# A change to a kernel

A Trainium2 kernel in Tile. Each change is traced through the code before it is run; then its result is given, and at the end why.

## The inputs

From the reference program:

~~~python
D_MODEL = 1024
BATCH = 1
SEQ = 256
DEPTH = 2
DEC_BATCH = 1
DEC_SEQ = 256
PAST_LEN = 128
GRID_W = 64
HEAD_DIM = 64
A_HEADS = D_MODEL // 256
A_V_DIM = 2 * HEAD_DIM
A_WIDTH = A_HEADS * A_V_DIM
B_HEADS = D_MODEL // 128
B_WIDTH = B_HEADS * HEAD_DIM
AB_IN = 3 * A_WIDTH + 3 * B_WIDTH
C_HEADS = D_MODEL // HEAD_DIM
C_KV_HEADS = C_HEADS // 4
C_GROUP = C_HEADS // C_KV_HEADS
C_IN = (C_HEADS + 2 * C_KV_HEADS) * HEAD_DIM
ROPE_AXIS_DIM = HEAD_DIM // 2
ROPE_THETA = 10000.0
NA_ROWS_MAX = 8
NA_COLS = 16
Q_BLOCK = 128
D_FF = 2816
NORM_EPS = 1e-6
N_EVEN = (DEPTH + 1) // 2
N_ODD = DEPTH // 2
kernel_name = 'hybrid_diff_na_axial_gqa_macaron_encoder'
_drawn_inputs = setup_inputs
def setup_inputs(seed: int = 0) -> dict:
    key = jax.random.key(seed)
    keys = jax.random.split(key, 32)
    def nrm(i, shape, scale):
        return scale * jax.random.normal(keys[i], shape, jnp.float32)
    def gain(i, shape):
        return 1.0 + 0.02 * jax.random.normal(keys[i], shape, jnp.float32)
    return {
        'x_prompt': nrm(0, (BATCH, SEQ, D_MODEL), 1.0),
        'x_sample': nrm(1, (DEC_BATCH, DEC_SEQ, D_MODEL), 1.0),
        'ffn1_norm': gain(2, (DEPTH, D_MODEL)),
        'ffn1_w_gate': nrm(3, (DEPTH, D_MODEL, D_FF), D_MODEL ** -0.5),
        'ffn1_w_up': nrm(4, (DEPTH, D_MODEL, D_FF), D_MODEL ** -0.5),
        'ffn1_w_down': nrm(5, (DEPTH, D_FF, D_MODEL), D_FF ** -0.5),
        'mix_norm': gain(6, (DEPTH, D_MODEL)),
        'ab_w_in': nrm(7, (N_EVEN, D_MODEL, AB_IN), D_MODEL ** -0.5),
        'ab_w_out': nrm(8, (N_EVEN, A_WIDTH + B_WIDTH, D_MODEL), (A_WIDTH + B_WIDTH) ** -0.5),
        'a_q_norm': gain(9, (N_EVEN, HEAD_DIM)),
        'a_k_norm': gain(10, (N_EVEN, HEAD_DIM)),
        'a_lambda_q1': nrm(11, (N_EVEN, HEAD_DIM), 0.1),
        'a_lambda_k1': nrm(12, (N_EVEN, HEAD_DIM), 0.1),
        'a_lambda_q2': nrm(13, (N_EVEN, HEAD_DIM), 0.1),
        'a_lambda_k2': nrm(14, (N_EVEN, HEAD_DIM), 0.1),
        'a_sub_norm': gain(15, (N_EVEN, A_V_DIM)),
        'b_q_norm': gain(16, (N_EVEN, HEAD_DIM)),
        'b_k_norm': gain(17, (N_EVEN, HEAD_DIM)),
        'b_rpb': nrm(18, (N_EVEN, B_HEADS, 2 * NA_ROWS_MAX - 1, 2 * NA_COLS - 1), 0.1),
        'c_w_in': nrm(19, (N_ODD, D_MODEL, C_IN), D_MODEL ** -0.5),
        'c_w_out': nrm(20, (N_ODD, C_HEADS * HEAD_DIM, D_MODEL), (C_HEADS * HEAD_DIM) ** -0.5),
        'c_q_norm': gain(21, (N_ODD, HEAD_DIM)),
        'c_k_norm': gain(22, (N_ODD, HEAD_DIM)),
        'ffn2_norm': gain(23, (DEPTH, D_MODEL)),
        'ffn2_w_gate': nrm(24, (DEPTH, D_MODEL, D_FF), D_MODEL ** -0.5),
        'ffn2_w_up': nrm(25, (DEPTH, D_MODEL, D_FF), D_MODEL ** -0.5),
        'ffn2_w_down': nrm(26, (DEPTH, D_FF, D_MODEL), D_FF ** -0.5),
        'final_norm': gain(27, (DEPTH, D_MODEL)),
    }
def setup_inputs(seed=0):
    import zlib
    import numpy as np
    out = dict(_drawn_inputs(seed))
    spreads = {}
    factors = {'ffn1_norm': 3.925,
     'mix_norm': 2.742,
     'a_q_norm': 4.968,
     'a_k_norm': 4.824,
     'a_lambda_k2': 2.714,
     'a_sub_norm': 5.149,
     'b_q_norm': 8.0,
     'b_k_norm': 8.0,
     'b_rpb': 4.661,
     'c_q_norm': 8.0,
     'c_k_norm': 8.0,
     'ffn2_norm': 5.307}
    for name, (base, spread) in spreads.items():
        noise = np.random.default_rng([zlib.crc32(name.encode()), seed]).standard_normal(out[name].shape)
        drawn = base * np.exp(spread * noise) if base else spread * noise
        out[name] = __import__('jax').numpy.asarray(drawn.astype(out[name].dtype))
    for name, factor in factors.items():
        out[name] = (out[name] * factor).astype(out[name].dtype)
    return out
~~~

## The kernel

This version passes the check below. Parts that the changes do not touch are left out, as marked.

~~~python
import math
from contextlib import ExitStack
import concourse.bass as bass
import concourse.tile as tile
from concourse import mybir
from concourse._compat import with_exitstack
F32 = mybir.dt.float32
F32R = mybir.dt.float32r
AF = mybir.ActivationFunctionType
ALU = mybir.AluOpType
AX = mybir.AxisListType
PSUM = bass.MemoryType.PSUM
P = 128
D = 1024
KC = D // P
T = 512
DFF = 2816
NFC = DFF // P
NH = 2
HF = NFC // NH
EPS = 1e-6
LAMBDA_INIT = 0.8 - 0.6 * math.exp(-0.3 * 0)
STAGES = 6
CST = {}
# ... lines 25 to 29 left out
NCST = _n
NPER = CST["lam"][0]
SIGNAL = 0.13
BANKS = {"acc": 3, "sc": 2, "tr": 2, "pv": 1}
class Clock:
    def __init__(self):
        self.t = {"pe": 0.0, "act": 0.0, "dve": 0.0, "pool": 0.0}
        self.at = {}
        self.used = {}
        self.rings = {}
    def spans(self, ap):
        pitch = max(ap.ap[0][0], 1)
        lo = ap.offset % pitch
        hi = lo + sum(st * (n - 1) for st, n in ap.ap[1:])
        name = ap.tensor.name
        return [(name, b) for b in range(lo // 128, hi // 128 + 1)]
    def ready(self, *waits):
        t = 0.0
        for w in waits:
            if isinstance(w, tuple):
                key, n = w
                last = self.rings.get(key, [])[-BANKS[key]:]
                last = last[:max(0, n - (BANKS[key] - len(last)))]
                t = max([t] + [self.used.get(name, 0.0) for name in last])
            else:
                t = max([t] + [self.at.get(k, (0.0, None))[0] for k in self.spans(w)])
        return t
    def alloc(self, t, key, bufs):
        ring = self.rings.setdefault(key, [])
        name = t.tensor.name
        if len(ring) >= bufs:
            self.at[name, "slot"] = (self.used.get(ring[-bufs], 0.0), None)
        ring.append(name)
        return t
    def issue(self, eng, cost, outs, ins):
        start = self.t[eng]
        for ap in outs + ins:
            for k in self.spans(ap) + [(ap.tensor.name, "slot")]:
# ... lines 68 to 77 left out
class Engine:
    def __init__(self, clock, name, eng):
        self.clock = clock
        self.name = name
        self.eng = eng
    def cost(self, op, out, ins, kw):
# ... lines 84 to 96 left out
        if op == "tensor_scalar":
            return 0.07 + 0.06 * (len(ins) > 1) + n / (960 if psum else 1920)
        return 0.07 + 0.06 * (op == "scalar_tensor_tensor") + n / 960
    def __getattr__(self, op):
        f = getattr(self.eng, op)
        def call(*args, **kw):
            outs = [args[0]] + ([kw["accum_out"]] if "accum_out" in kw else [])
            ins = [a for a in args[1:] if hasattr(a, "tensor")]
            ins += [a for k, a in kw.items() if hasattr(a, "tensor") and k != "accum_out"]
            size = ins[0] if op == "tensor_reduce" else args[0]
            self.clock.issue(self.name, self.cost(op, size, ins, kw), outs, ins)
            return f(*args, **kw)
        return call
class WeightStream:
    def __init__(self, nc, A, V, clock, raw_pool, pool, pieces):
        self.nc = nc
        self.A = A
        self.V = V
        self.clock = clock
        self.raw_pool = raw_pool
        self.pool = pool
        self.pieces = pieces
        self.raw = {}
        self.ready = {}
        self.n_dma = 0
        self.n_split = 0
        self.n_use = 0
        self.col = 0
    def load_to(self, i):
        while self.n_dma <= min(i, len(self.pieces) - 1):
            src = self.pieces[self.n_dma]
            n = src.shape[1]
            t = self.raw_pool.tile([P, 2048], F32, tag="raw", name=f"raw{self.n_dma}")
            self.nc.sync.dma_start(t[:, :n], src)
            self.raw[self.n_dma] = (t, n)
            self.n_dma += 1
    def load_parts(self, n):
        src = self.pieces[0].rearrange("p (g k f) -> p g k f", g=2, k=n)
        t = self.raw_pool.tile([P, 2048], F32, tag="raw", name="raw0")
        self.raw[0] = (t, 2048)
        self.n_dma = 1
        for i in range(n):
            self.nc.sync.dma_start(t.rearrange("p (g k f) -> p g k f", g=2, k=n)[:, :, i], src[:, :, i])
            yield
    def split_part(self, n, i):
        t, _ = self.raw[0]
        if i == 0:
            hi = self.clock.alloc(self.pool.tile([P, 2048], F32R, tag="wh", name="wh0"), "wh", 3)
            lo = self.clock.alloc(self.pool.tile([P, 2048], F32R, tag="wl", name="wl0"), "wl", 3)
            self.ready[0] = (hi, lo)
            self.n_split = 1
        t, hi, lo = [a.rearrange("p (g k f) -> p g k f", g=2, k=n)[:, :, i] for a in (t, *self.ready[0])]
        self.A.activation(hi, t, AF.Copy)
        self.V.tensor_tensor(lo, t, hi.bitcast(F32), ALU.subtract)
    def split_some(self, i, cols):
        if self.n_split > min(i, len(self.pieces) - 1):
            return False
        k = self.n_split
        self.load_to(k)
        t, n = self.raw[k]
        if self.col == 0:
            hi = self.clock.alloc(self.pool.tile([P, 2048], F32R, tag="wh", name=f"wh{k}"), "wh", 3)
            lo = self.clock.alloc(self.pool.tile([P, 2048], F32R, tag="wl", name=f"wl{k}"), "wl", 3)
            self.ready[k] = (hi, lo)
        hi, lo = self.ready[k]
        c = slice(self.col, min(self.col + cols, n))
        self.A.activation(hi[:, c], t[:, c], AF.Copy)
        self.V.tensor_tensor(lo[:, c], t[:, c], hi[:, c].bitcast(F32), ALU.subtract)
        self.col += cols
        if self.col >= n:
            self.col = 0
            self.n_split += 1
            del self.raw[k]
        return True
    def pump(self, i, slices):
        parts = 0
        if self.n_split <= self.n_use:
            parts = -(-(2048 - self.col) // 512)
        if parts >= slices - 2 or max(self.clock.t["act"], self.clock.t["dve"]) <= self.clock.t["pe"]:
            self.split_some(i, 512)
    def split_to(self, i):
        while self.split_some(i, 2048):
            pass
    def next(self, ahead=2):
        i = self.n_use
        self.n_use += 1
        self.split_to(i + ahead)
        self.load_to(i + 4)
        return self.ready.pop(i)
@with_exitstack
def hybrid_trunk_kernel(ctx, tc, x, cst, wgu1, wd1, wgu2, wd2, win_ab, wout_ab, win_c, wout_c, ali, nab, y):
    nc = tc.nc
    clock = Clock()
    V = Engine(clock, "dve", nc.vector)
    A = Engine(clock, "act", nc.scalar)
    G = Engine(clock, "pool", nc.gpsimd)
    PE = Engine(clock, "pe", nc.tensor)
    per = ctx.enter_context(tc.tile_pool(name="per", bufs=1))
    rawp = ctx.enter_context(tc.tile_pool(name="rawp", bufs=2))
    wp = ctx.enter_context(tc.tile_pool(name="wp", bufs=3))
    sm = ctx.enter_context(tc.tile_pool(name="sm", bufs=4))
    acc_p = ctx.enter_context(tc.tile_pool(name="acc_p", bufs=BANKS["acc"], space=PSUM))
    sc_p = ctx.enter_context(tc.tile_pool(name="sc_p", bufs=BANKS["sc"], space=PSUM))
    tr_p = ctx.enter_context(tc.tile_pool(name="tr_p", bufs=BANKS["tr"], space=PSUM))
    pv_p = ctx.enter_context(tc.tile_pool(name="pv_p", bufs=BANKS["pv"], space=PSUM))
    ctx.enter_context(tc.manual_schedule())
    def acc(name):
        return clock.alloc(acc_p.tile([P, T], F32, tag="acc", name=name), "acc", BANKS["acc"])
    def trp(name):
        return clock.alloc(tr_p.tile([P, T], F32, tag="tr", name=name), "tr", BANKS["tr"])
    def scp(name):
        return clock.alloc(sc_p.tile([P, T], F32, tag="sc", name=name), "sc", BANKS["sc"])
    def pvp(name):
        return clock.alloc(pv_p.tile([P, T], F32, tag="pv", name=name), "pv", BANKS["pv"])
    def small(w, name):
        return sm.tile([P, 8], F32, tag=name, name=name)[:, :w]
    pieces = []
    for l in range(2):
        for h in range(NH):
            pieces += [wgu1[l, h * HF + f] for f in range(HF)]
            pieces += [wd1[l, h, d] for d in range(KC)]
        if l == 0:
# ... lines 219 to 221 left out
        for h in range(NH):
            pieces += [wgu2[l, h * HF + f] for f in range(HF)]
            pieces += [wd2[l, h, d] for d in range(KC)]
    ws = WeightStream(nc, A, V, clock, rawp, wp, pieces)
    cs = per.tile([P, NPER], F32, name="cs")
    nc.sync.dma_start(cs, cst[:, :NPER])
    X = per.tile([P, KC, T], F32, name="X")
    first = ws.load_parts(KC // 2)
    for c in range(KC):
        nc.sync.dma_start(X[:, c, :], x[c])
        if c % 2 == 0:
            next(first)
    ws.load_to(1)
    def C(name, a=0, b=None):
        o, w = CST[name]
        return cs[:, o + a:o + (w if b is None else b)]
    ident = C("ident")
    def gain(norm, l, c):
        j = (norm * 2 + l) * KC + c
        return C("gain", j, j + 1)
    ones = per.tile([P, P], F32, name="ones")
    V.memset(ones, 1.0)
    mhalf = per.tile([P, 16], F32, name="mhalf")
    V.memset(mhalf, -0.5)
    A.activation(small(1, "nm"), ones[:, 0:1], AF.Silu)
    warm = pvp("warm")
    for _ in range(11):
        PE.matmul(warm[:, :P], lhsT=ones, rhs=ones, start=True, stop=True)
    def pow_rsqrt(out, var):
        G.tensor_tensor(out, var, mhalf[:, :out.shape[1]], ALU.pow)
    class Norm:
        def __init__(self, gains, finals=None):
            self.gains = gains
            self.finals = finals
        def feed(self, c):
            self.feed_split(c)
            self.feed_squares(c, V)
        def feed_split(self, c):
            if c == 0:
                self.hi = per.tile([P, KC, T], F32R, tag="xh", name="xh")
                self.lo = per.tile([P, KC, T], F32R, tag="xl", name="xl")
                self.sums = [per.tile([P, T], F32, tag=f"sum{i}", name=f"sum{i}")
                             for i in range(1 if self.finals is None else 2)]
            g = self.gains[c]
            A.activation(self.hi[:, c], X[:, c], AF.Identity, scale=g)
            V.scalar_tensor_tensor(self.lo[:, c], in0=X[:, c], scalar=g, in1=self.hi[:, c].bitcast(F32),
                                   op0=ALU.mult, op1=ALU.subtract)
        def feed_squares(self, c, adder, tag="sq"):
            for i, s in enumerate(self.sums):
                sc = 1.0 if i == 0 else self.finals[c]
                if c == 0:
                    A.activation(s, X[:, c], AF.Square, scale=sc)
                else:
                    q = per.tile([P, T], F32, tag=tag, name="sq")
                    A.activation(q, X[:, c], AF.Square, scale=sc)
                    adder.tensor_tensor(s, s, q, ALU.add)
        def stats(self):
            ps = pvp("stat")
            n = len(self.sums)
            for i, s in enumerate(self.sums):
                for j in range(4):
                    PE.matmul(ps[:, 4 * i + j:4 * i + j + 1], lhsT=s[:, j * P:(j + 1) * P], rhs=ones[:, 0:1],
                              start=True, stop=True)
            m = small(4, "m")
            V.tensor_scalar(m, ps[:, 0:4], 1.0 / D, EPS, op0=ALU.mult, op1=ALU.add)
            self.r = per.tile([P, 4], F32, tag="r", name="r")
            pow_rsqrt(self.r, m)
            self.s = self.r
            if n == 2:
                r2 = small(4, "r2")
                V.tensor_tensor(r2, self.r, self.r, ALU.mult)
                m2 = small(4, "m2")
                V.scalar_tensor_tensor(m2, in0=ps[:, 4:8], scalar=1.0 / D, in1=r2, op0=ALU.mult, op1=ALU.mult)
                m3 = small(4, "m3")
                V.tensor_scalar(m3, m2, 1.0, EPS, op0=ALU.mult, op1=ALU.add)
                q2 = small(4, "q2")
                pow_rsqrt(q2, m3)
                self.s = per.tile([P, 4], F32, tag="s", name="s")
                V.tensor_tensor(self.s, q2, self.r, ALU.mult)
        def spread(self, r, pool, tag):
            return self.spread_done(self.spread_start(r), pool, tag)
        def spread_start(self, r):
            dg = per.tile([P, 4, P], F32, tag="sq", name="dg")
            V.tensor_tensor(dg, ident.unsqueeze(1).to_broadcast([P, 4, P]),
                            r.unsqueeze(2).to_broadcast([P, 4, P]), ALU.mult)
            return dg
        def spread_done(self, dg, pool, tag):
            ps = pvp("bc")
            PE.matmul(ps, lhsT=ones, rhs=dg.rearrange("p a b -> p (a b)"), start=True, stop=True)
            out = pool.tile([P, T], F32, tag=tag, name=tag, bufs=1)
            V.tensor_copy(out, ps)
            return out
    def product(ps, terms, first=True, last=True):
        n = len(terms)
        for i, (wh, wl, xh, xl) in enumerate(terms):
            PE.matmul(ps, lhsT=wh, rhs=xh, start=(first and i == 0), stop=False)
            PE.matmul(ps, lhsT=wh, rhs=xl, start=False, stop=False)
            PE.matmul(ps, lhsT=wl, rhs=xh, start=False, stop=(last and i == n - 1))
    def product_t(ps, terms, first=True, last=True):
        n = len(terms)
        for i, (xh, xl, wh, wl) in enumerate(terms):
            PE.matmul(ps, lhsT=xh, rhs=wh, start=(first and i == 0), stop=False)
            PE.matmul(ps, lhsT=xh, rhs=wl, start=False, stop=False)
            PE.matmul(ps, lhsT=xl, rhs=wh, start=False, stop=(last and i == n - 1))
    def ffn(norm, nxt, boundary=None, start=False):
        with tc.tile_pool(name="ffn", bufs=2, reuse_waits="tile") as fp:
            S = None
            for h in range(NH):
                acts = []
                held = []
                for f in range(HF):
                    begin = h == 0 and f == 0
                    wh, wl = ws.next(0 if start and h == 0 and f < 2 else 1 if begin else 2)
                    wh = wh.rearrange("p (g k f) -> p g k f", g=2, k=KC)
                    wl = wl.rearrange("p (g k f) -> p g k f", g=2, k=KC)
                    pss = [acc("gu"), acc("gu")] if begin else []
                    held.append(pss)
                    order = [(g, k) for g in range(2) for k in range(KC)]
                    if begin and start:
                        order = [(g, k) for k in range(KC) for g in range(2)]
                    for g, k in order:
                        if len(pss) <= g:
                            pss.append(acc("gu"))
                        product(pss[g], [(wh[:, g, k], wl[:, g, k], norm.hi[:, k], norm.lo[:, k])], k == 0, k == KC - 1)
                        if h == 0 and (f, g, k) == ((1, 0, 2) if start else (0, 0, KC - 1)):
                            norm.stats()
                            if start:
                                ws.split_some(2, 1024)
                            dg = norm.spread_start(norm.s)
                            if start:
                                ws.split_some(2, 1024)
                        spread = h == 0 and (f, g, k) == ((1, 0, 5) if start else (0, 1, KC - 1))
                        if spread:
                            S = norm.spread_done(dg, fp, "S")
                        if S is None or not (spread or (g, k) == (1, KC - 1)):
                            continue
                        gate, up = held.pop(0)
                        gs = fp.tile([P, T], F32, tag="gs", name="gs")
                        V.tensor_tensor(gs, gate, S, ALU.mult)
                        sg = fp.tile([P, T], F32, tag="sg", name="sg")
                        A.activation(sg, gs, AF.Silu)
                        us = fp.tile([P, T], F32, tag="us", name="us")
                        V.tensor_tensor(us, up, S, ALU.mult)
                        a32 = fp.tile([P, T], F32, tag="a32", name="a32")
                        V.tensor_tensor(a32, sg, us, ALU.mult)
                        ah = fp.tile([P, T], F32R, tag="ah", name="ah", bufs=HF + 3)
                        al = fp.tile([P, T], F32R, tag="al", name="al", bufs=HF + 3)
                        A.activation(ah, a32, AF.Copy)
                        V.tensor_tensor(al, a32, ah.bitcast(F32), ALU.subtract)
                        acts.append((ah, al))
                    if start and h == 0 and f == 1:
                        ws.split_to(3)
                    elif begin and not start:
                        ws.split_to(ws.n_use + 1)
                    if boundary is not None and h == 0:
                        if f == 0:
                            dg = norm.spread_start(norm.r)
                        if f == 1:
                            R = norm.spread_done(dg, fp, "R")
                        if 2 <= f < 2 + KC:
                            c = f - 2
                            V.scalar_tensor_tensor(X[:, c], in0=X[:, c], scalar=boundary[c], in1=R,
                                                   op0=ALU.mult, op1=ALU.mult)
                if h == NH - 1 and isinstance(nxt, Last):
                    nxt.pool = fp
                    down_last(acts, nxt)
                    break
                for d in range(KC):
                    wh, wl = ws.next()
                    wh = wh[:, :HF * P].rearrange("p (f d) -> p f d", f=HF)
                    wl = wl[:, :HF * P].rearrange("p (f d) -> p f d", f=HF)
                    ps = acc("dn")
                    product(ps, [(wh[:, f], wl[:, f], acts[f][0], acts[f][1]) for f in range(HF)])
                    V.scalar_tensor_tensor(X[:, d], in0=ps, scalar=0.5, in1=X[:, d], op0=ALU.mult, op1=ALU.add)
                    if h == NH - 1:
                        nxt.feed(d)
    class Last:
        def __init__(self, gains):
            self.gains = gains
            self.sq = {}
            self.s = per.tile([P, T], F32, tag="sum0", name="lsum")
        def feed(self, d):
            if d == 0:
                A.activation(self.s, X[:, d], AF.Square)
            else:
                q = per.tile([P, T], F32, tag="sq", name="sq")
                A.activation(q, X[:, d], AF.Square)
                V.tensor_tensor(self.s, self.s, q, ALU.add)
            A.activation(X[:, d], X[:, d], AF.Identity, scale=self.gains[d])
        def part(self, d, cols):
            if d not in self.sq:
                self.sq[d] = per.tile([P, T], F32, tag=("sq", "sum1")[d % 2], name="sq")
            A.activation(self.sq[d][:, cols], X[:, d, cols], AF.Square)
            A.activation(X[:, d, cols], X[:, d, cols], AF.Identity, scale=self.gains[d])
        def stats(self, cols):
            n = (cols.stop - cols.start) // P
            terms = [self.s] + [self.sq[d] for d in sorted(self.sq)]
            ps = pvp("stat")
            for j in range(n):
                for i, q in enumerate(terms):
                    PE.matmul(ps[:, j:j + 1], lhsT=q[:, cols.start + j * P:cols.start + (j + 1) * P], rhs=ones[:, 0:1],
                              start=(i == 0), stop=(i == len(terms) - 1))
            m = small(n, "m")
            V.tensor_scalar(m, ps[:, :n], 1.0 / D, EPS, op0=ALU.mult, op1=ALU.add)
            r = small(n, "r2")
            pow_rsqrt(r, m)
            self.dg = self.pool.tile([P, 4, P], F32, tag="gs", name="dg")[:, :n]
            V.tensor_tensor(self.dg, ident.unsqueeze(1).to_broadcast([P, n, P]),
                            r.unsqueeze(2).to_broadcast([P, n, P]), ALU.mult)
        def spread(self, cols):
            n = cols.stop - cols.start
            ps = pvp("bc")[:, :n]
            PE.matmul(ps, lhsT=ones, rhs=self.dg.rearrange("p a b -> p (a b)"), start=True, stop=True)
            return ps
        def put(self, cols, R, groups):
            n = cols.stop - cols.start
            for eng, c0, c1 in groups:
                eng.tensor_tensor(X[:, c0:c1, cols], X[:, c0:c1, cols],
                                  R.unsqueeze(1).to_broadcast([P, c1 - c0, n]), ALU.mult)
                nc.sync.dma_start(y[c0:c1, :, cols].rearrange("c p t -> p c t"), X[:, c0:c1, cols])
    def down_last(acts, last):
        def weights():
            w = ws.next()
            return [a[:, :HF * P].rearrange("p (f d) -> p f d", f=HF) for a in w]
        def term(w, f, cols):
            return [(w[0][:, f], w[1][:, f], acts[f][0][:, cols], acts[f][1][:, cols])]
        def add(d, ps, cols):
            V.scalar_tensor_tensor(X[:, d, cols], in0=ps, scalar=0.5, in1=X[:, d, cols], op0=ALU.mult, op1=ALU.add)
        every = slice(0, T)
        for d in range(KC - 2):
            w = weights()
            ps = acc("dn")
            for f in range(HF):
                product(ps, term(w, f, every), f == 0, f == HF - 1)
            add(d, ps, every)
            last.feed(d)
        w = [weights(), weights()]
        halves = [slice(0, 256), slice(256, T)]
        for cols in halves:
            for j in range(2):
                ps = acc("dn")[:, :256]
                for f in range(HF):
                    product(ps, term(w[j], f, cols), f == 0, f == HF - 1)
                    if cols is halves[1] and (j, f) == (0, 3):
                        last.stats(halves[0])
                add(KC - 2 + j, ps, cols)
                last.part(KC - 2 + j, cols)
                if cols is halves[1] and j == 0:
                    last.put(halves[0], last.spread(halves[0]), [(V, c, c + 2) for c in range(0, KC, 2)])
        last.stats(halves[1])
        last.put(halves[1], last.spread(halves[1]), [(V, c, c + 2) for c in range(0, KC, 2)])
    class Interleave:
        def __init__(self, **buffers):
            self.free = buffers
            self.tasks = []
        def take(self, *names):
            for n in names:
                self.free[n] -= 1
                assert self.free[n] >= 0, n
        def give(self, *names):
            for n in names:
                self.free[n] += 1
        def add(self, gen):
            t = [gen, None, None, None]
            self.tasks.append(t)
            self.run(t)
        def run(self, t):
            r = next(t[0], None)
            if r is None:
                self.tasks.remove(t)
            else:
                t[1:] = r
        def can(self, t):
            return all(self.free[n] > 0 for n in t[2])
        def step(self, force=False):
            for t in [t for t in self.tasks if not t[3]]:
                if self.can(t) and clock.ready(*t[1]) <= max(clock.t["dve"], clock.t["pe"]) + 0.3:
                    self.run(t)
            able = [t for t in self.tasks if self.can(t)]
            for t in able:
                if t[3] and clock.ready(*t[1]) <= clock.t["pe"] + 0.1:
                    self.run(t)
                    return True
            if force:
                assert able, "no task can run"
                self.run(min(able, key=lambda t: clock.ready(*t[1])))
                return True
            return False
        def need(self, name):
            while self.free[name] <= 0:
                self.step(True)
    def in_proj_group(norm, w, req, stats, il):
        wh, wl = w
        wh = wh.rearrange("p (k n) -> p k n", k=KC)
        wl = wl.rearrange("p (k n) -> p k n", k=KC)
        il.need("acc")
        ps = acc("ip")
        for j in range(2):
            t = 2 * req + j
            cols = slice(t * P, (t + 1) * P)
            for k in range(KC):
                product_t(ps[:, j * 256:(j + 1) * 256], [(norm.hi[:, k, cols], norm.lo[:, k, cols], wh[:, k], wl[:, k])],
                          k == 0, k == KC - 1)
                if k % 4 == 3:
                    ws.pump(ws.n_use + 1, 8 - (4 * req + 2 * j + k // 4))
                    if not (j == 1 and k == KC - 1):
                        il.step()
        if stats:
            norm.stats()
        return ps
    def out_proj(merged, nxt, il, korder):
        class Out:
            def __init__(self, d, w):
                self.d = d
                self.w = [a.rearrange("p (d k n) -> p d k n", d=2, k=KC) for a in w]
                self.ps = None
                self.left = list(korder)
            def bank(self):
                if not il.tasks:
                    return True
                return il.free["acc"] > 0 and clock.ready(("acc", 1)) <= clock.t["pe"]
            def some(self, n):
                done = 0
                while done < n and self.left and merged.ready(self.left[0]) and (self.ps is not None or self.bank()):
                    k = self.left.pop(0)
                    if self.ps is None:
                        il.need("acc")
                        il.take("acc")
                        self.ps = acc("op")
                    wh, wl = self.w
                    j = self.d % 2
                    product(self.ps, [(wh[:, j, k], wl[:, j, k], merged.hi[:, k], merged.lo[:, k])],
                            k == korder[0], not self.left)
                    done += 1
                if done and not self.left:
                    il.give("acc")
                    V.tensor_tensor(X[:, self.d], self.ps, X[:, self.d], ALU.add)
                    nxt.feed(self.d)
                return done
# ... lines 561 to 563 left out
        while il.tasks:
            ws.pump(ws.n_use, 100)
            if not il.step():
# ... lines 567 to 569 left out
                else:
                    il.step(True)
        ws.split_to(ws.n_use)
        for i, o in enumerate(outs):
            o.some(KC)
            if i == 1:
# ... lines 576 to 581 left out
    def put_split(h, l, ps, scale=None):
        if scale is None:
            A.activation(h, ps, AF.Copy)
            V.tensor_tensor(l, ps, h.bitcast(F32), ALU.subtract)
        else:
            A.activation(h, ps, AF.Identity, scale=scale)
            V.scalar_tensor_tensor(l, in0=ps, scalar=scale, in1=h.bitcast(F32), op0=ALU.mult, op1=ALU.subtract)
    class Merged:
        def __init__(self, pool, il):
            self.il = il
            self.hi = pool.tile([P, KC, T], F32R, name="mh", bufs=1)
            self.lo = pool.tile([P, KC, T], F32R, name="ml", bufs=1)
            self.have = set()
        def ready(self, c):
            if not {(c, 0), (c, 1)} <= self.have:
                return False
            return not self.il.tasks or clock.ready(self.lo[:, c]) <= clock.t["pe"] + 0.1
        def put(self, c, req, ps, scale=None):
            cols = slice(req * 256, (req + 1) * 256)
            self.have.add((c, req))
            put_split(self.hi[:, c, cols], self.lo[:, c, cols], ps, scale)
    def scores(il, q, k, pool, bias, scale=None):
        sc = [scp("sc") for _ in range(2)]
        for qt in range(2):
            for j in range(2):
# ... lines 607 to 610 left out
        e = pool.tile([P, 2, 2, 256], F32, tag="e", name="e")
        nm = small(4, "nm")
        sums = small(4, "sums")
        for j in range(2):
            if bias is None:
                V.tensor_reduce(nm[:, 2 * j:2 * j + 2], sc[j].rearrange("p (a k) -> p a k", a=2), AX.X,
                                ALU.max, negate=True)
                V.tensor_tensor(nm[:, 2 * j:2 * j + 2], nm[:, 2 * j:2 * j + 2], scale[:, j], ALU.mult)
            for qt in range(2):
                i = 2 * j + qt
                s = sc[j][:, qt * 256:(qt + 1) * 256]
                if bias is None:
                    A.activation(e[:, j, qt], s, AF.Exp, bias=nm[:, i:i + 1], scale=scale[:, j, qt:qt + 1],
                                 accum_out=sums[:, i:i + 1])
                else:
                    V.tensor_tensor_reduce(e[:, j, qt], s, bias(j, qt), -1.0, 3.0e38, op0=ALU.add, op1=ALU.min,
                                           accum_out=nm[:, i:i + 1])
                    A.activation(e[:, j, qt], e[:, j, qt], AF.Exp, bias=nm[:, i:i + 1], scale=-1.0,
                                 accum_out=sums[:, i:i + 1])
        return e, sums
    def inverse(sums):
        rec = small(4, "rec")
        V.reciprocal(rec, sums)
        return rec
    def evacuate(out, ps):
        if clock.t["act"] <= clock.t["dve"]:
            A.activation(out, ps, AF.Copy)
        else:
            V.tensor_copy(out, ps)
    def transpose_probs(p, pool):
        tp = trp("pt")
        for kt in range(2):
            for qt in range(2):
                PE.transpose(tp[:, kt * 256 + qt * P:kt * 256 + (qt + 1) * P], p[:, qt, kt * P:(kt + 1) * P], ident)
        return tp
    def pair_unit(il, e, sums, pool, pt_bufs, values, put, needs=()):
        yield [sums], [], False
        rec = inverse(sums)
        for j in range(2):
            for qt in range(2):
                i = 2 * j + qt
                V.tensor_scalar(e[:, j, qt], e[:, j, qt], rec[:, i:i + 1], None, op0=ALU.mult)
        yield [e, ("tr", 2)], ["PT2"], True
        pts = []
        il.take("PT2")
        for j in range(2):
            tp = transpose_probs(e[:, j], pool)
            pt = pool.tile([P, 2, 256], F32, tag="PT", name="PT", bufs=pt_bufs)
            evacuate(pt.rearrange("p a b -> p (a b)"), tp)
            pts.append(pt)
        il.give("e")
        yield pts + [("pv", 1)], ["pv", *needs], True
        pv = pvp("pv")
        for kt in range(2):
            for j in range(2):
                PE.matmul(pv[64 * j:64 * j + 64, :256], lhsT=values(kt, j), rhs=pts[j][:, kt], start=(kt == 0),
                          stop=(kt == 1), skip_group_check=True)
        il.give("PT2")
        put(pv[:, :256])
    def head_norms(norm, ps, req):
        sq = per.tile([P, T], F32, tag="sq", name="hsq")
        for j in range(2):
            t = 2 * req + j
            cols = slice(j * 256, (j + 1) * 256)
            A.activation(sq[:, cols], ps[:, cols], AF.Square, scale=norm.r[:, t:t + 1])
        yield [sq], [], False
        ss = small(8, "ss")
        V.tensor_reduce(ss, sq.rearrange("p (a d) -> p a d", d=64), AX.X, ALU.add)
        ms = small(8, "ms")
        V.tensor_scalar(ms, ss, 1.0 / 64, EPS, op0=ALU.mult, op1=ALU.add)
        rs = small(8, "rs")
        pow_rsqrt(rs, ms)
        return rs
    def scaled(norm, rs, req):
        out = small(8, "rt")
        V.tensor_tensor(out.rearrange("p (t a) -> p t a", t=2), rs.rearrange("p (t a) -> p t a", t=2),
                        norm.r[:, 2 * req:2 * req + 2].unsqueeze(2).to_broadcast([P, 2, 4]), ALU.mult)
        return out
    def mixer_ab(norm, nxt):
        with tc.tile_pool(name="ab", bufs=2, reuse_waits="tile") as ap:
            il = Interleave(acc=3, T=2, qkT=2, e=2, PT=8, PT2=4, o=2, pv=1, va0=0, va1=0)
            merged = Merged(ap, il)
            V_ = {}
            tabs = {}
            lamc = per.tile([P, T], F32, tag="sq", name="lamc")[:, :256]
            nc.sync.dma_start(lamc, cst[:, NPER:NPER + 256])
            lamp = ap.tile([P, 2, 64], F32, tag="o", name="lamp", bufs=2)
            lamv = lamc.rearrange("p (a b d) -> p a b d", a=2, b=2)
            V.tensor_tensor(lamp, lamv[:, :, 0], lamv[:, :, 1], ALU.mult)
            lams = ap.tile([P, 2], F32, name="lams", bufs=1)
            V.tensor_reduce(lams, lamp, AX.X, ALU.add)
            lame = ap.tile([P, 2], F32, name="lame", bufs=1)
            A.activation(lame, lams, AF.Exp)
            coef = ap.tile([P, 4], F32, name="coef", bufs=1)
            V.memset(coef, 1.0)
            nl = ap.tile([P, 1], F32, name="nl", bufs=1)
            V.tensor_tensor(nl, lame[:, 1:2], lame[:, 0:1], ALU.subtract)
            for i in (2, 3):
                V.tensor_scalar(coef[:, i:i + 1], nl, 1.0, -LAMBDA_INIT, op0=ALU.mult, op1=ALU.add)
            asub = ap.tile([P, 1], F32, name="asub", bufs=1)
            V.tensor_scalar(asub, C("asub"), 1.0 - LAMBDA_INIT, None, op0=ALU.mult)
            qk = ap.tile([P, 4], F32, name="qkg", bufs=1)
# ... lines 713 to 715 left out
            def load_tab(key, src):
                t = ap.tile([P, 2, 256], F32, tag="tab", name="tab", bufs=4)
                nc.sync.dma_start(t, src)
                tabs[key] = t
            def v_group(ps, req, half, name):
                if name not in V_:
                    V_[name] = ap.tile([P, 4, 512], F32, tag="V", name=name, bufs=1)
                for j in range(2):
                    t = 2 * req + j
                    A.activation(V_[name][:, t, half * 256:(half + 1) * 256], ps[:, j * 256:(j + 1) * 256],
                                 AF.Identity, scale=norm.r[:, t:t + 1])
            def qk_prepare(ps, req, gq, unit):
                il.take("acc")
                rs = yield from head_norms(norm, ps, req)
                yield [rs], ["T"], False
                il.take("T")
                il.give("acc")
                rs = scaled(norm, rs, req)
                tt = ap.tile([P, 512], F32, tag="T", name="T")
                V.tensor_tensor(tt.rearrange("p (a d) -> p a d", d=64), ps.rearrange("p (a d) -> p a d", d=64),
                                rs.unsqueeze(2).to_broadcast([P, 8, 64]), ALU.mult)
                yield [tt, ("tr", 1)], ["qkT"], True
                il.take("qkT")
                tp = trp("qkt")
                for j in range(2):
                    for b in range(2):
                        PE.transpose(tp[:, b * 256 + j * P:b * 256 + (j + 1) * P],
                                     tt[:, j * 256 + b * P:j * 256 + (b + 1) * P], ident)
                qkh = ap.tile([P, 2, 256], F32R, tag="qkh", name="qkh", bufs=2)
                qkl = ap.tile([P, 2, 256], F32R, tag="qkl", name="qkl", bufs=2)
                for b in range(2):
                    put_split(qkh[:, b], qkl[:, b], tp[:, b * 256:(b + 1) * 256], qk[:, gq + b:gq + b + 1])
                il.give("T")
                yield [qkl, ("sc", 2)], ["e"], True
                yield from unit((qkh[:, 0], qkl[:, 0]), (qkh[:, 1], qkl[:, 1]), req)
            def na_unit(hp):
                def run(q, k, req):
                    e, sums = scores(il, q, k, ap, lambda j, qt: tabs["n", 2 * hp + j][:, qt])
                    il.give("qkT")
                    yield from pair_unit(
                        il, e, sums, ap, 8,
                        lambda kt, j: V_["vb"][:, 2 * req + kt, (2 * hp + j) * 64:(2 * hp + j + 1) * 64],
                        lambda ps: merged.put(4 + hp, req, ps))
                return run
            def diff_unit(h):
                def run(q, k, req):
                    e, sums = scores(il, q, k, ap, lambda j, qt: tabs["d", h][:, qt])
                    il.give("qkT")
                    yield [sums], [], False
                    cf = small(4, "cf")
                    V.tensor_tensor(cf, inverse(sums), coef, ALU.mult)
                    for qt in range(2):
                        V.tensor_scalar(e[:, 1, qt], e[:, 1, qt], cf[:, 2 + qt:3 + qt], None, op0=ALU.mult)
                        V.scalar_tensor_tensor(e[:, 0, qt], in0=e[:, 0, qt], scalar=cf[:, qt:qt + 1],
                                               in1=e[:, 1, qt], op0=ALU.mult, op1=ALU.add)
                    yield [e, ("tr", 1)], ["PT"], True
                    il.take("PT")
                    tp = transpose_probs(e[:, 0], ap)
                    pt = ap.tile([P, 2, 256], F32, tag="PT", name="PT", bufs=8)
                    evacuate(pt.rearrange("p a b -> p (a b)"), tp)
                    il.give("e")
                    yield [pt, ("pv", 1)], ["o", "pv", f"va{req}"], True
                    il.take("o", "pv")
                    pv = pvp("pv")
                    for qt in range(2):
                        for kt in range(2):
                            PE.matmul(pv[:, qt * P:(qt + 1) * P], lhsT=pt[:, kt, qt * P:(qt + 1) * P],
                                      rhs=V_["va"][:, 2 * req + kt, h * P:(h + 1) * P],
                                      start=(kt == 0), stop=(kt == 1))
                    il.give("PT")
                    ss = small(2, "oss")
                    o = ap.tile([P, 2, P], F32, tag="o", name="o", bufs=2)
                    for qt in range(2):
                        A.activation(o[:, qt], pv[:, qt * P:(qt + 1) * P], AF.Square, accum_out=ss[:, qt:qt + 1])
                    ms = small(2, "oms")
                    V.tensor_scalar(ms, ss, 1.0 / P, EPS, op0=ALU.mult, op1=ALU.add)
                    rs = small(2, "ors")
# ... lines 793 to 827 left out
    def mixer_c(norm, nxt):
        with tc.tile_pool(name="cc", bufs=2, reuse_waits="tile") as ap:
            il = Interleave(acc=3, T=2, qT=2, e=2, PT2=2, pv=1, k0=0, k1=0, v0=0, v1=0)
            merged = Merged(ap, il)
            vt = ap.tile([P, 4, 256], F32, name="cv", bufs=1)
            kTh = ap.tile([P, 4, T], F32R, name="kTh", bufs=1)
            kTl = ap.tile([P, 4, T], F32R, name="kTl", bufs=1)
            rope = {}
            o0, o1 = CST["cq"][0], NCST
            ropec = ap.tile([P, o1 - o0], F32, name="ropec", bufs=1)
            nc.sync.dma_start(ropec, cst[:, o0:o1])
            def RC(name):
                o, w = CST[name]
                return ropec[:, o - o0:o - o0 + w]
            for nm in ("cq", "ck"):
                rc = ap.tile([P, 2, 64], F32, name=nm + "c", bufs=1)
                rsn = ap.tile([P, 2, 64], F32, name=nm + "s", bufs=1)
# ... lines 845 to 849 left out
            def roped(ps, req, nm, buffer):
# ... lines 851 to 856 left out
                a = ap.tile([P, 512], F32, tag="ra", name="ra")
                b = ap.tile([P, 512], F32, tag="rb", name="rb", bufs=1)
# ... lines 859 to 869 left out
            def k_prepare(ps, req):
                a, rs = yield from roped(ps, req, "ck", "e")
                kd = ap.tile([P, 2, 4, 2, 64], F32, tag="e", name="kd")
# ... lines 873 to 887 left out
            def q_prepare(ps, req, kv):
# ... lines 889 to 896 left out
                qTh = ap.tile([P, 2, 256], F32R, tag="qTh", name="qTh", bufs=2)
                qTl = ap.tile([P, 2, 256], F32R, tag="qTl", name="qTl", bufs=2)
# ... lines 899 to 904 left out
            def unit(q, b, req, kv, rs):
                e, sums = scores(il, q, [a[:, kv, req * 256:(req + 1) * 256] for a in (kTh, kTl)], ap, None,
                                 rs.rearrange("p (q b j) -> p b j q", q=2, b=2)[:, b])
                if b == 1:
                    il.give("qT")
                yield from pair_unit(il, e, sums, ap, 4,
                                     lambda kt, j: vt[:, 2 * req + kt, kv * 64:(kv + 1) * 64],
                                     lambda ps: merged.put(2 * kv + b, req, ps), [f"v{req}"])
# ... lines 913 to 928 left out
    def gains(norm, l):
        return [gain(norm, l, c) for c in range(KC)]
    comb = per.tile([P, KC], F32, name="comb")
# ... lines 932 to 966 left out
def kernel(**inputs):
# ... lines 968 to 974 left out
    def gate_up(g, u):
        w = np.stack([g, u], 1).reshape(2, 2, KC, P, NFC, P)
        return con(w.transpose(0, 4, 3, 1, 2, 5)).reshape(2, NFC, P, 2 * KC * P)
    def down(w):
        w = w.reshape(2, NH, HF, P, KC, P)
        return con(w.transpose(0, 1, 4, 3, 2, 5)).reshape(2, NH, KC, P, HF * P)
    def in_proj(w, cols):
        w = w[:, cols].reshape(KC, P, -1, 256)
        return con(w.transpose(2, 1, 0, 3)).reshape(-1, P, KC * 256)
    def out_proj(w):
        w = w.reshape(KC, P, 4, 2, P)
        return con(w.transpose(2, 1, 3, 0, 4)).reshape(4, P, 2 * KC * P)
# ... lines 987 to 1011 left out
    cos = np.tile(np.cos(ang).astype(f32).reshape(256, 1, 32), (1, 2, 1)).reshape(256, 64)
    sn = np.sin(ang).astype(f32).reshape(256, 32)
    sin = np.concatenate([-sn, sn], 1)
    def tok(t):
        return con(t.reshape(2, P, 64).transpose(1, 0, 2)).reshape(P, 128)
    def rows(v):
        return np.broadcast_to(v[None, :], (P, v.shape[0]))
# ... lines 1019 to 1021 left out
    parts = {
# ... lines 1023 to 1025 left out
        "qk": np.stack([np.tile(a[k][0], 2) for k in ("a_q_norm", "a_k_norm", "b_q_norm", "b_k_norm")], 1),
# ... lines 1027 to 1040 left out
    args = [nc.dram_tensor(k, v.shape, F32, kind="ExternalInput").ap() for k, v in arrays.items()]
    args.append(nc.dram_tensor("y", (KC, P, T), F32, kind="ExternalOutput").ap())
# ... lines 1043 to 1048 left out
~~~

## The check

Each version is built for the chip and then run in the instruction-level simulator with its race detector on. The run must end, and the outputs must be finite and agree with the reference within bounds. A version can fail by a data race, a semaphore race, a deadlock, NaN or inf, wrong values, a read of memory that it has not written, or a refusal by the build. The simulator fills memory that was never written with NaN and refuses most reads of bytes that still belong to an earlier tile. Tile gives a tile its slot at its first write; tiles of one tag take their slots in the order in which the code first writes them, while other ready work may be reordered; a deadlock over slots is found when the kernel is built. The race detector takes semaphore waits and drains, with what follows from them, as order. Queue order serves between TensorE's matmuls and transposes, except in the row-tile case below; on another engine it does not order a compute instruction's write after an earlier compute instruction's read, whatever the distance. It also counts as data races, when nothing orders them, two engines on one PSUM bank and 32-partition quadrant, reads included; two matmuls from different row tiles of one tiling mode into one bank and quadrant; and two Pool instructions in which different Q7 cores both read or both write the same 16 partitions, the cores being counted from each operand's start partition. A wait on an engine's compute instruction covers its earlier compute instructions. Most reads of SBUF or PSUM bytes last written under another tensor's name are refused, padding included.

## Change 1, to the kernel above

~~~diff
--- before.py
+++ after.py
@@ -413,32 +413,34 @@
                 self.sq[d] = per.tile([P, T], F32, tag=("sq", "sum1")[d % 2], name="sq")
             A.activation(self.sq[d][:, cols], X[:, d, cols], AF.Square)
             A.activation(X[:, d, cols], X[:, d, cols], AF.Identity, scale=self.gains[d])
-        def stats(self, cols):
+        def sums(self, cols, terms):
             n = (cols.stop - cols.start) // P
-            terms = [self.s] + [self.sq[d] for d in sorted(self.sq)]
-            ps = pvp("stat")
-            for j in range(n):
-                for i, q in enumerate(terms):
-                    PE.matmul(ps[:, j:j + 1], lhsT=q[:, cols.start + j * P:cols.start + (j + 1) * P], rhs=ones[:, 0:1],
-                              start=(i == 0), stop=(i == len(terms) - 1))
+            if self.s in terms:
+                self.ps = pvp("stat")
+            for q in terms:
+                for j in range(n):
+                    PE.matmul(self.ps[:, j:j + 1], lhsT=q[:, cols.start + j * P:cols.start + (j + 1) * P],
+                              rhs=ones[:, 0:1], start=(q is self.s), stop=(q is self.sq[KC - 1]), skip_group_check=True)
+        def mean(self, cols):
+            n = (cols.stop - cols.start) // P
             m = small(n, "m")
-            V.tensor_scalar(m, ps[:, :n], 1.0 / D, EPS, op0=ALU.mult, op1=ALU.add)
-            r = small(n, "r2")
-            pow_rsqrt(r, m)
+            V.tensor_scalar(m, self.ps[:, :n], 1.0 / D, EPS, op0=ALU.mult, op1=ALU.add)
+            self.r = small(n, "r2")
+            pow_rsqrt(self.r, m)
+        def spread_start(self, cols):
+            n = (cols.stop - cols.start) // P
             self.dg = self.pool.tile([P, 4, P], F32, tag="gs", name="dg")[:, :n]
             V.tensor_tensor(self.dg, ident.unsqueeze(1).to_broadcast([P, n, P]),
-                            r.unsqueeze(2).to_broadcast([P, n, P]), ALU.mult)
+                            self.r.unsqueeze(2).to_broadcast([P, n, P]), ALU.mult)
         def spread(self, cols):
             n = cols.stop - cols.start
-            ps = pvp("bc")[:, :n]
-            PE.matmul(ps, lhsT=ones, rhs=self.dg.rearrange("p a b -> p (a b)"), start=True, stop=True)
-            return ps
-        def put(self, cols, R, groups):
+            self.R = pvp("bc")[:, :n]
+            PE.matmul(self.R, lhsT=ones, rhs=self.dg.rearrange("p a b -> p (a b)"), start=True, stop=True)
+        def put(self, cols, c0, c1):
             n = cols.stop - cols.start
-            for eng, c0, c1 in groups:
-                eng.tensor_tensor(X[:, c0:c1, cols], X[:, c0:c1, cols],
-                                  R.unsqueeze(1).to_broadcast([P, c1 - c0, n]), ALU.mult)
-                nc.sync.dma_start(y[c0:c1, :, cols].rearrange("c p t -> p c t"), X[:, c0:c1, cols])
+            V.tensor_tensor(X[:, c0:c1, cols], X[:, c0:c1, cols],
+                            self.R.unsqueeze(1).to_broadcast([P, c1 - c0, n]), ALU.mult)
+            nc.sync.dma_start(y[c0:c1, :, cols].rearrange("c p t -> p c t"), X[:, c0:c1, cols])
     def down_last(acts, last):
         def weights():
             w = ws.next()
@@ -456,20 +458,29 @@
             add(d, ps, every)
             last.feed(d)
         w = [weights(), weights()]
-        halves = [slice(0, 256), slice(256, T)]
-        for cols in halves:
+        a, b, c = slice(0, 256), slice(256, 384), slice(384, T)
+        after = {
+            (b, 0, 7): [(last.sums, a, "all"), (last.mean, a), (last.spread_start, a)],
+            (b, 1, 10): [(last.spread, a), (last.put, a, 0, 2), (last.put, a, 2, 4)],
+            (c, 0, 5): [(last.sums, b, "all"), (last.mean, b), (last.put, a, 4, 6), (last.spread_start, b)],
+            (c, 0, 10): [(last.put, a, 6, 8)],
+            (c, 1, 6): [(last.spread, b), (last.sums, c, "early")],
+            (c, 1, 10): [(last.put, b, 0, 4), (last.sums, c, "late"), (last.mean, c), (last.put, b, 4, 8),
+                         (last.spread_start, c), (last.spread, c), (last.put, c, 0, 4), (last.put, c, 4, 8)],
+        }
+        for cols in (a, b, c):
             for j in range(2):
-                ps = acc("dn")[:, :256]
+                ps = acc("dn")[:, :cols.stop - cols.start]
                 for f in range(HF):
                     product(ps, term(w[j], f, cols), f == 0, f == HF - 1)
-                    if cols is halves[1] and (j, f) == (0, 3):
-                        last.stats(halves[0])
-                add(KC - 2 + j, ps, cols)
-                last.part(KC - 2 + j, cols)
-                if cols is halves[1] and j == 0:
-                    last.put(halves[0], last.spread(halves[0]), [(V, c, c + 2) for c in range(0, KC, 2)])
-        last.stats(halves[1])
-        last.put(halves[1], last.spread(halves[1]), [(V, c, c + 2) for c in range(0, KC, 2)])
+                    if f == HF - 1:
+                        add(KC - 2 + j, ps, cols)
+                        last.part(KC - 2 + j, cols)
+                    for do, *args in after.get((cols, j, f), []):
+                        if do == last.sums:
+                            q = [last.s, last.sq[KC - 2], last.sq[KC - 1]] if args[1] != "early" else [last.s, last.sq[KC - 2]]
+                            args[1] = q[2:] if args[1] == "late" else q
+                        do(*args)
     class Interleave:
         def __init__(self, **buffers):
             self.free = buffers
~~~

### Trace

1. Hunks in the diff's order.
 - `stats(cols)` becomes `sums(cols, terms)` and `mean(cols)`. The PSUM tile (pool `pv_p`, tag "pv", 1 buffer) is now kept in `self.ps`. The loops are swapped, with terms outside and token columns `j` inside.
 - `spread_start` builds `dg` (tag "gs", 2 buffers) from `self.r` (tag "r2", 4 buffers).
 - `spread` keeps the second "pv" tile in `self.R`. `put` handles one channel range on V, with a DMA from `X` to `y`.
 - `down_last`: token ranges are a = 0:256, b = 256:384, c = 384:512. A table `after` issues the pieces between products. `acc` slices are 256, 128 and 128 wide.

2. Python side of the table. Keys such as `(b, 0, 7)` hold slices, whose hashing depends on the interpreter version; the page does not show it, so nothing is rested on that. `for do, *args` makes `args` a list, so `args[1] = ...` is legal. For "all", `q` is [s, sq6, sq7]. For "early" it is [s, sq6]. For "late" the else value is three terms and `q[2:]` leaves [sq7]. `if self.s in terms` is true for "all" and "early", so a new `ps` is taken there, and "late" continues the "early" one. HF = 22 / 2 = 11, so f = 10 is the last trip and `add` and `part` precede the table entry there.

3. Are the new reads written first? `sums(a)` at (b, 0, 7) reads `sq[6][:, a]` and `sq[7][:, a]`, which both `last.part` calls of range a wrote. `sums(b)` at (c, 0, 5) follows both parts of b. `sums(c, "early")` at (c, 1, 6) needs `sq[6][:, c]`, written at (c, 0, 10). "late" at (c, 1, 10) needs `sq[7][:, c]`, written by `part(7, c)` just above it. `self.s` was complete after `last.feed(5)`. No unwritten bytes are read here.

4. The stationary slices: for a, n = 2 and j covers 0:128 and 128:256; for b, n = 1 with 256:384; for c, n = 1 with 384:512. `dg[:, :n]` flattens to n*128 columns, equal to the width of `self.R`. Every matmul output in `sums`, in `spread` and over the ranges a, b and c is at most 256 columns of one bank. The shapes agree.

5. Accumulation bits for a. With terms outside, the issue order in one bank is:
 - s, j=0, `start` true: column 0 overwritten, its bit set.
 - s, j=1, `start` true: column 1 overwritten.
 - sq6, j=0, `start` false; sq6, j=1; sq7, j=0; sq7, j=1.

 Does the second start disturb column 0? The Trainium skill's PSUM page says a first matmul clears the bits over the whole 2 KiB bank on the quadrants it writes, and that a second open group there makes the first one's next matmul overwrite. All four quadrants are written (128 output rows). So after (s, j=1), column 0's bit is clear. (sq6, j=0) overwrites the sum from `self.s` with sq6 alone, then sq7 adds.

 Column 0 therefore holds the squares of channels 6 and 7 only: 2 of 8 chunks, for tokens 0..127. The mean is roughly a quarter, so the inverse root is about twice too large. `skip_group_check=True` silences the check and leaves the bits alone. The former code finished each `j` before the next start, so it did not meet this. Columns of b and c have n = 1 and are unaffected. This is a finite wrong value for 128 tokens in every schedule that runs.

6. The "pv" slot, with BANKS["pv"] = 1. Tiles in order of first write:
 - stat(a), at (b, 0, 7); last reader `mean(a)`.
 - bc(a), at (b, 1, 10); readers `put(a,0,2)`, `put(a,2,4)`, then `put(a,4,6)` at (c, 0, 5) and `put(a,6,8)` at (c, 0, 10).
 - stat(b), first write by `sums(b)` at (c, 0, 5).
 - bc(b), at (c, 1, 6); readers `put(b,0,4)` and `put(b,4,8)` at (c, 1, 10).
 - stat(c), first write by `sums(c, "early")` at (c, 1, 6).
 - bc(c), at (c, 1, 10).

 Does a reader of an old tile follow the first write of its successor? Yes, twice.

7. First case, at (c, 0, 5). The list is `sums(b)`, `mean(b)`, `put(a,4,6)`, `spread_start(b)`, and `put(a,6,8)` comes five products later. stat(b) needs the only bank, still held by bc(a) until `put(a,6,8)` has read `self.R`. In the written V order, `mean(b)` stands before `put(a,4,6)` and `put(a,6,8)`. `mean(b)` waits for the PE matmuls of `sums(b)`, those wait for the bank's release, and the release waits for `put(a,6,8)`, which sits behind `mean(b)` on V. That is a cycle.

8. Could the puts move ahead of `mean(b)`? They depend only on `X` and `self.R`, so a free scheduler could hoist them. The kernel enters `tc.manual_schedule()`, and the program is built around written order: `Clock` models each engine's queue, and `Interleave` counts "pv" and takes it in `diff_unit` where the tile lives across yields. That bookkeeping points to instructions staying in written order. In that order nothing breaks the cycle.

9. Second case, at (c, 1, 6). `sums(c, "early")` first writes stat(c) while bc(b) has both its puts still to come. On V, `add(7, ps, c)` comes before `put(b,0,4)` and needs the products f = 7..10, which are behind the blocked matmuls on PE. Also `mean(c)` stands before `put(b,4,8)` yet reads stat(c). Two more cycles of the same kind, so the first is not a lone slip.

10. Remaining places. `dg` shares "gs" with 2 buffers: dg(a) is read by `spread(a)` at (b, 1, 10) before dg(b) is written, and dg(c) follows `spread(b)`, so no trap. `small` tiles have 4 buffers. `put` on V has one PSUM input and one SBUF input, which is legal. `acc` tiles are read by `add` at f = 10 before the next allocation needs their slot. `X[:, 6:8, a]` is final before `put(a,6,8)`.

11. Weighing. Two faults stand. The overwritten column of step 5 gives wrong values on any schedule that runs. The slot cycle of step 7 stops the kernel when it is built, if written order per engine holds under `manual_schedule`, and would be met before any value is computed. A hoisting scheduler would let it run into step 5, so passing is very unlikely. Forecast: a deadlock over the single "pv" bank, with wrong values as the second possibility.

Verdict before the run: it deadlocks (chance of passing: 3 in 100).

### Result

The version deadlocked.

~~~text
DeadlockException: Deadlock detected!
Tile stat_14223 (needed by I-14224, InstMatmult from kernel.py::108) is waiting for a slot of tag 'pv' of pool 'pv_p' (bufs=1); all of that tag's slots are held by bc_14198.
If the tiles on a line above must be live at the same time, raise bufs= for their tag or give some of them another tag.
  line 1054, in kernel: with tile.TileContext(nc) as tc:
~~~

## Trying a fix

Step 7 found it: `stat_14223` is range b's `self.ps`, `I-14224` its first matmul, and `bc_14198` range a's `self.R`, holding the single `pv` slot. A repair gives statistics another bank, which also cures step 9; step 5's loop order needs mending as well.

~~~diff
--- before.py
+++ after.py
@@ -417,7 +417,7 @@
             n = (cols.stop - cols.start) // P
             if self.s in terms:
-                self.ps = pvp("stat")
-            for q in terms:
-                for j in range(n):
+                self.ps = scp("stat")
+            for j in range(n):
+                for q in terms:
                     PE.matmul(self.ps[:, j:j + 1], lhsT=q[:, cols.start + j * P:cols.start + (j + 1) * P],
                               rhs=ones[:, 0:1], start=(q is self.s), stop=(q is self.sq[KC - 1]), skip_group_check=True)
~~~

Tag `sc` has two slots, idle in this last part, and each statistic is read by `mean` before the next is written. `pv` then holds only the three `bc` tiles, each with its last `put` written before the next `spread`. Eight banks remain in use. With `j` outside, column 0 is complete before column 1's start clears the bits. Ranges b and c have one column, so the early and late split stays sound. The remaining risk is an unseen conflict in lines left out. Chance of passing: 93 in 100.

The patched version passed the check.

The pass confirms that the slot wait is gone, and that the sums come out within bounds with `j` outside. It does not prove the loop swap by itself, since no run had the `scp` line alone, and the patched version was not run on a chip. The patch cures the fault, with all ranges and issue points kept. It gives up the change's terms-outside order and borrows an `sc` slot.

## Why change 1 failed

The deciding rule, from the message: a tile waits until its tag has a free slot, and the slot is freed only after the last use of the tile that holds it. In the kernel before the change, `put` issued every group of a half before the next `pvp`, so no reader of "bc" stood behind a later "stat".

On a chip. The build stops while the instructions are being ordered, so no program exists and nothing reaches a chip.

The trace in hindsight. Steps 6 and 7 decided it. One detail of step 2 is false: for "late" the three-term list is the value taken when `args[1] != "early"` holds, and the else value is the two-term list; the result, [sq7], stands. Step 8 rested on a guess that `tc.manual_schedule()` keeps written order; the deadlock is consistent with it. Step 2 left slice hashing open; the build passed those lookups, so it worked. The two cycles of step 9 were not reached; the patched version lacks them, since its "stat" and "bc" use different tags. Step 5's fault was not run alone. It follows from the Trainium skill's PSUM page, and the patched version avoids it by finishing each column before the next `start` in the bank.

To carry over. When a change splits the readers of a tile held in a one-buffer tag and issues them at later points, list the tag's tiles by first write. Where a tile's last reader is issued after the next tile's first write, check that nothing ahead of that reader on its engine waits for that write or for what is queued behind it. Where loops are swapped so that several columns accumulate in one PSUM bank, check that no other column's `start` on the same quadrants falls between a column's matmuls.
